# A change to a kernel

A Trainium2 kernel in Tile. Each change is traced through the code before it is run; then its result is given, and at the end why.

## The inputs

From the reference program:

~~~python
D_MODEL = 1024
BATCH = 1
SEQ = 512
DEPTH = 2
GRID_W = 64
CTX_LEN = 256
N_ADA = 9
EPS = 1e-6
NEG_INF = -1e30
ROPE_BASE = 10000.0
D_FF = ((8 * D_MODEL // 3 + 127) // 128) * 128
HEAD_DIM = 64
NA_HEADS = 4
NA_WIN_ROWS = 8
NA_WIN_COLS = 16
NA_QBLOCK_COLS = 16
NA_KBLOCK_COLS = 32
D_A = NA_HEADS * HEAD_DIM
GM_GROUPS = 4
GM_WIDTH = 64
GM_CHUNK = 128
D_B = GM_GROUPS * GM_WIDTH
DA_HEADS = 4
DA_QK_DIM = 64
DA_V_DIM = 2 * DA_QK_DIM
DA_QBLOCK = 128
D_C = DA_HEADS * DA_V_DIM
D_QK_C = DA_HEADS * 2 * DA_QK_DIM
D_MIX = D_A + D_B + D_C
SPLIT_SIZES = (D_A, D_A, D_A, D_B, D_B, D_QK_C, D_QK_C, D_C)
SPLIT_POINTS = (D_A, 2 * D_A, 3 * D_A, 3 * D_A + D_B, 3 * D_A + 2 * D_B,
                3 * D_A + 2 * D_B + D_QK_C, 3 * D_A + 2 * D_B + 2 * D_QK_C)
D_IN = 3 * D_A + 2 * D_B + 2 * D_QK_C + D_C
kernel_name = "hybrid_natten_gmlp_diffattn_dit_block"
_first_inputs = setup_inputs
_narrow_inputs = setup_inputs
~~~

The reference program's inputs, by name, type and shape:

~~~text
x: float32 [1, 512, 1024]
c: float32 [1, 1024]
ctx: float32 [1, 256, 1024]
c_ctx: float32 [1024]
w_ada: float32 [2, 1024, 9216]
b_ada: float32 [2, 9216]
ffn1_w1: float32 [2, 1024, 2816]
ffn1_w3: float32 [2, 1024, 2816]
ffn1_w2: float32 [2, 2816, 1024]
w_in: float32 [2, 1024, 2816]
w_out: float32 [2, 1024, 1024]
na_rpb: float32 [2, 4, 15, 31]
gm_ws: float32 [2, 4, 128, 128]
gm_bs: float32 [2, 4, 128]
gm_norm: float32 [2, 4, 64]
da_lq1: float32 [2, 64]
da_lk1: float32 [2, 64]
da_lq2: float32 [2, 64]
da_lk2: float32 [2, 64]
da_subln: float32 [2, 128]
ffn2_w1: float32 [2, 1024, 2816]
ffn2_w3: float32 [2, 1024, 2816]
ffn2_w2: float32 [2, 2816, 1024]
final_norm: float32 [1024]
~~~

## The kernel

This version passes the check below. Parts that the changes do not touch are left out, as marked.

~~~python
import math
from contextlib import ExitStack
import numpy as np
import concourse.bass as bass
import concourse.tile as tile
from concourse import mybir
from concourse._compat import with_exitstack
from concourse.masks import make_identity
F32 = mybir.dt.float32
F32R = mybir.dt.float32r
AF = mybir.ActivationFunctionType
ALU = mybir.AluOpType
AX = mybir.AxisListType
PSUM = bass.MemoryType.PSUM
DRAM = bass.MemoryType.DRAM
P = 128
D = 1024
NK = D // P
DFF = 2816
NF = DFF // P
LAT = 512
CTX = 256
TOK = LAT + CTX
DEPTH = 2
NH = 4
GRID = 64
EPS = 1e-6
NEG = -1e30
UB = 6
UW = UB * P
AW = 512
NADA = 9 * NK
LEAD = 2 * NK
OFF = {"qa": 0, "ka": 256, "va": 512, "ub": 768, "vb": 1024, "qd": 1280, "kd": 1792, "vd": 2304}
KC0 = [min(max(16 * j - 8, 0), GRID - 32) for j in range(4)]
CL = (0, LAT, 0)
CC = (LAT, CTX, 1)
CLA = (0, 256, 0)
CLB = (256, 256, 0)
GROUPS = [[0, 1]] + [list(range(a, a + 4)) for a in range(2, NF, 4)]
def ffn_steps():
    seq = [("up2", [0, 1])]
    nxt = 2
    for g in GROUPS:
        while nxt <= min(g[-1] + 1, NF - 1):
            seq.append(("up", [nxt]))
            nxt += 1
        seq.append(("down", g))
    return seq
def att_blocks(l):
    c0 = {n: o // P for n, o in OFF.items()}
    seq = []
    for k in range(NK):
        seq += [("win", l, 0, k, c0["va"]), ("win", l, 0, k, c0["va"] + 1)]
        seq += [("win", l, 0, k, c0["qa"]), ("win", l, 0, k, c0["ka"])]
    def nat(name, i):
        return [("win", l, 0, k, c0[name] + 2 * i + j) for k in range(NK) for j in range(2)]
    def col(name, i):
        return [("win", l, 0, k, c0[name] + i) for k in range(NK)]
    seq += nat("vb", 0) + col("ub", 0) + col("ub", 1) + col("qa", 1) + col("ka", 1)
    for h in range(NH):
        if h % 2 == 0:
            seq += nat("vd", h // 2)
        seq += col("kd", h) + col("qd", h)
    for part in (range(0, 4), range(4, NK)):
        for d in range(NK):
            seq += [("wout", l, 0, k, d) for k in part]
    return seq
def stream_order():
    order = []
    for l in range(DEPTH):
        for which in (1, 2):
            for kind, ffs in ffn_steps():
                if kind == "up2":
                    for k in range(NK):
                        for ff in ffs:
                            order += [("w1", l, which, k, ff), ("w3", l, which, k, ff)]
                elif kind == "up":
                    for w in ("w1", "w3"):
                        order += [(w, l, which, k, ffs[0]) for k in range(NK)]
                else:
                    for d in range(NK):
                        order += [("w2", l, which, ff, d) for ff in ffs]
# ... lines 84 to 86 left out
ORDER = stream_order()
POS = {b: i for i, b in enumerate(ORDER)}
NU = -(-len(ORDER) // UB)
class Weights:
    def __init__(self, nc, big, rawp, src):
        self.nc, self.big, self.rawp, self.src = nc, big, rawp, src
        self.raw, self.tiles = {}, {}
        self.dma_at = self.conv_at = self.cur = 0
        self.ahead_by = 4
    def _dma(self, u):
        while self.dma_at <= min(u, NU - 1):
            t = self.rawp.tile([P, UW], F32, name="wraw", tag="raw")
            self.nc.sync.dma_start(out=t, in_=self.src[self.dma_at])
            self.raw[self.dma_at] = t
            self.dma_at += 1
    def _conv(self, u):
        nc = self.nc
        while self.conv_at <= min(u, NU - 1):
            self._dma(self.conv_at + 2)
            raw = self.raw.pop(self.conv_at)
            t = self.big.tile([P, 2, UW], F32R, name="w", tag="T6")
            nc.scalar.activation(t[:, 0], raw, AF.Copy)
            nc.gpsimd.tensor_tensor(t[:, 1], raw, t[:, 0].bitcast(F32), ALU.subtract)
            self.tiles[self.conv_at] = t
            self.conv_at += 1
    def ahead(self, limit=None):
        if self.conv_at <= self.cur + (self.ahead_by if limit is None else limit):
            self._conv(self.conv_at)
    def get(self, key, n=1):
        i = POS[key]
        u, o = divmod(i, UB)
        self.cur = max(self.cur, u)
        self._conv(u)
        t = self.tiles[u]
        return t[:, 0, o * P : (o + n) * P], t[:, 1, o * P : (o + n) * P]
@with_exitstack
def trunk(ctx: ExitStack, tc, a, out):
    nc = tc.nc
    big = ctx.enter_context(tc.tile_pool(name="big", bufs=27))
    rawp = ctx.enter_context(tc.tile_pool(name="rawp", bufs=5))
    tmpp = ctx.enter_context(tc.tile_pool(name="tmpp", bufs=6))
    accp = ctx.enter_context(tc.tile_pool(name="accp", bufs=2))
    cst = ctx.enter_context(tc.tile_pool(name="cst", bufs=1))
    sml = ctx.enter_context(tc.tile_pool(name="sml", bufs=4))
    psA = ctx.enter_context(tc.tile_pool(name="psA", bufs=2, space=PSUM))
    psB = ctx.enter_context(tc.tile_pool(name="psB", bufs=4, space=PSUM))
    drp = ctx.enter_context(tc.tile_pool(name="drp", bufs=1, space=DRAM))
    ctx.enter_context(tc.manual_schedule())
    def t6(shape, dt, name):
        return big.tile(shape, dt, name=name, tag="T6")
    def tmp(n, name="tmp"):
        return tmpp.tile([P, n], F32, name=name, tag="tmp")
    def bank(shape=(P, 512), name="bk"):
        return psB.tile(list(shape), F32, name=name, tag="B")
    def banks(name="bks"):
        return psA.tile([P, 2, 512], F32, name=name, tag="A")
    def small(n, name):
        return sml.tile([P, n], F32, name=name, tag=name)
    def f(ap):
        return ap.bitcast(F32)
    def touch(func):
        nc.scalar.activation(spare, ones[:, 0:1], func)
    def split(hi, lo, src, scale=None):
        if scale is None:
            nc.scalar.activation(hi, src, AF.Copy)
            nc.vector.tensor_tensor(lo, src, f(hi), ALU.subtract)
        else:
            nc.scalar.activation(hi, src, AF.Copy, scale=scale)
            nc.vector.scalar_tensor_tensor(lo, src, scale, f(hi), ALU.mult, ALU.subtract)
    def mm3(o, s, m, first, last):
        nc.tensor.matmul(o, s[0], m[0], start=first, stop=False)
        nc.tensor.matmul(o, s[0], m[1], start=False, stop=False)
        nc.tensor.matmul(o, s[1], m[0], start=False, stop=last)
    def pair(t, cols, rows=slice(None)):
        return t[rows, 0, cols], t[rows, 1, cols]
    ident = cst.tile([P, P], F32, name="ident")
    make_identity(nc, ident)
    ones = cst.tile([P, P], F32, name="ones")
    nc.vector.memset(ones, 1.0)
    spare = cst.tile([P, 1], F32, name="spare")
    mhalf = cst.tile([P, 24], F32, name="mhalf")
    nc.vector.memset(mhalf, -0.5)
    cT = cst.tile([P, NK, 2], F32, name="cT")
    cpad = tmp(NK * 32, "cpad").rearrange("p (k w) -> p k w", w=32)
    nc.vector.memset(cpad, 0.0)
    sel = cst.tile([P, 2], F32, name="sel")
    nc.vector.tensor_reduce(sel, ident.rearrange("p (j w) -> p w j", w=32)[:, 0:2], AX.X, ALU.add)
    cB = cst.tile([P, 2, 2, AW], F32, name="cB")
    part = cst.tile([P, NK, 4], F32, name="part")
    bada = cst.tile([P, DEPTH, 72], F32, name="bada")
    modT = [cst.tile([P, 72, 2], F32, name=f"modT{l}") for l in range(DEPTH)]
    s1 = [cst.tile([P, 3, NK, 2], F32, name=f"s1_{l}") for l in range(DEPTH)]
    gt = [cst.tile([P, 3, NK, 2], F32, name=f"gt_{l}") for l in range(DEPTH)]
    fin = cst.tile([P, NK], F32, name="fin")
    subg = cst.tile([P, DEPTH], F32, name="subg")
    lam = cst.tile([P, DEPTH], F32, name="lam")
    nc.sync.dma_start(out=cT, in_=a["cT"])
    nc.sync.dma_start(out=bada, in_=a["badaT"])
    class Ada:
        def __init__(self):
            self.units = [(l, n) for l in range(DEPTH) for n in range(NADA)][LEAD:]
            self.at = self.dma_at = 0
            self.raw = {}
            self.done = {(0, m) for m in range(2)}
        def fetch(self, u):
            while self.dma_at <= min(u, len(self.units) - 1):
                l, n = self.units[self.dma_at]
                t = t6([P, 3, AW], F32, "araw")
                nc.sync.dma_start(out=t[:, 0:2], in_=a["wadaT"][l, n])
                self.raw[self.dma_at] = t
                self.dma_at += 1
        def unit(self):
            if self.at >= len(self.units):
                return
            l, n = self.units[self.at]
            self.fetch(self.at)
            raw = self.raw.pop(self.at)
            self.at += 1
            for v in range(2):
                for h in range(2):
                    nc.vector.tensor_tensor_reduce(
                        out=raw[:, 2],
                        in0=raw[:, h],
                        in1=cB[:, v, h],
                        op0=ALU.mult,
                        op1=ALU.add,
                        scale=1.0,
                        scalar=0.0,
                        accum_out=part[:, n % NK, 2 * v + h : 2 * v + h + 1],
                    )
            if n % NK == NK - 1:
                m = n // NK
                sums = small(2 * NK, "asum")
                halves = part.rearrange("p c (v h) -> p c v h", h=2)
                s2 = sums.rearrange("p (c v) -> p c v", v=2)
                nc.vector.tensor_tensor(s2, halves[:, :, :, 0], halves[:, :, :, 1], ALU.add)
                self.store(l, NK * m, NK, sums)
                self.done.add((l, m))
        def store(self, l, c0, n, src):
            nc.vector.tensor_tensor(
                modT[l][:, c0 : c0 + n, :],
                src.rearrange("p (c v) -> p c v", v=2),
                bada[:, l, c0 : c0 + n, None].to_broadcast([P, n, 2]),
                ALU.add,
            )
        def need(self, l, m):
            while (l, m) not in self.done:
                self.unit()
            self.derive(l, m, 0, NK)
        def derive(self, l, m, k0, n):
            src = modT[l][:, 8 * m + k0 : 8 * m + k0 + n, :]
            if m % 3 == 1:
                nc.vector.tensor_scalar(s1[l][:, m // 3, k0 : k0 + n], src, 1.0, None, ALU.add)
            elif m % 3 == 2:
                nc.vector.tensor_scalar(gt[l][:, m // 3, k0 : k0 + n], src, 1.0 if m == 5 else 0.5, None, ALU.mult)
    ada = Ada()
    W = Weights(nc, big, rawp, a["wst"])
    X = [None] * 4
    def xs(d, ch):
        return X[d // 2][:, d % 2, ch[0] : ch[0] + ch[1]]
    class Norm:
        def __init__(self, ch):
            self.ch = ch
            self.acc = accp.tile([P, ch[1]], F32, name="acc", tag="acc")
            self.n, self.sq = 0, None
        def add(self, src):
            n = self.ch[1]
            if self.n == 0:
                nc.scalar.activation(self.acc, src, AF.Square)
            else:
                sq = tmp(n, "sq")
                nc.scalar.activation(sq, src, AF.Square)
                self.push()
                self.sq = sq
            self.n += 1
        def push(self):
            if self.sq is not None:
                nc.vector.tensor_tensor(self.acc, self.acc, self.sq, ALU.add)
                self.sq = None
        def root(self, count):
            self.push()
            nt = self.ch[1] // P
            self.bc = ps = bank(name="bc")
            for t in range(nt):
                nc.tensor.matmul(ps[:, t : t + 1], self.acc[:, t * P : (t + 1) * P], ones[:, 0:1], start=True, stop=True)
            self.rs = rstd(ps[:, 0:nt], nt, count)
        def spread(self):
            spread(self.rs, self.ch[1] // P, self.bc)
    def rstd(src, n, count):
        ms = small(24, "ms")
        nc.vector.tensor_scalar(ms[:, 0:n], src, 1.0 / count, EPS, ALU.mult, ALU.add)
        rs = small(24, "rs")
        nc.gpsimd.tensor_tensor(rs[:, 0:n], ms[:, 0:n], mhalf[:, 0:n], ALU.pow)
        return rs
    def diag(rs, n, c0=0):
        dg = tmp(512, "dg")
        nc.vector.tensor_tensor(
            dg[:, 0 : n * P].rearrange("p (t q) -> p t q", q=P),
            ident[:, None, :].to_broadcast([P, n, P]),
            rs[:, c0 : c0 + n, None].to_broadcast([P, n, P]),
            ALU.mult,
        )
        return dg
    def spread(rs, n, ps):
        dg = diag(rs, n)
        nc.tensor.matmul(ps[:, 0 : n * P], ones, dg[:, 0 : n * P], start=True, stop=True)
        return ps
    def norm_gen(nm, xn, l, sub, run=NK):
        c0, n, v = nm.ch
        nm.root(D)
        yield
        nm.spread()
        yield
        sh = [modT[l][:, 24 * sub + k, v : v + 1] for k in range(NK)]
        last = None
        def low(k, val):
            hi, lo = pair(xn[k], slice(c0, c0 + n))
            nc.vector.scalar_tensor_tensor(lo, val, sh[k], f(hi), ALU.add, ALU.subtract)
        for k in range(NK):
            val = tmp(n, "val")
            nc.vector.scalar_tensor_tensor(val, xs(k, nm.ch), s1[l][:, sub, k, v : v + 1], nm.bc[:, 0:n], ALU.mult, ALU.mult)
            nc.scalar.activation(xn[k][:, 0, c0 : c0 + n], val, AF.Identity, bias=sh[k])
            if last is not None:
                low(*last)
                yield
            last = (k, val)
            if k % run == run - 1:
                low(*last)
                last = None
                yield
    def drain(g):
        for _ in g:
            pass
    class Prep:
        def __init__(self, chs, l=None, sub=None):
            self.chs, self.l, self.sub = chs, l, sub
            if l is not None:
                ada.need(l, 3 * sub)
                ada.need(l, 3 * sub + 1)
                self.xn = new_xn()
            self.gens = []
        def start(self, nm):
            nm.push()
            self.gens.append(norm_gen(nm, self.xn, self.l, self.sub))
        def tick(self, seg, step):
            for c, g in enumerate(self.gens):
                n = 0
                if len(self.chs) > 2:
                    n = step in (1, 6) if seg == c + 1 else seg == c + 2
                elif c == 0:
                    n = (0, 1, 0, 0, 1, 1, 1, 1)[step] if seg == 1 else 2
                elif seg == 2:
                    n = (0, 0, 0, 1, 0, 1, 4, 4)[step]
                for _ in range(n):
                    next(g, None)
        def finish(self, c):
            drain(self.gens[c])
    PACE, PACE0 = (0, 1, 1), (2, 1, 1)
    def up_tail(ps1, ps3, n, g, c0):
        s = tmp(n, "silu")
        nc.scalar.activation(s, ps1, AF.Silu)
        nc.vector.tensor_tensor(s, s, ps3, ALU.mult)
        hi, lo = pair(g, slice(c0, c0 + n))
        split(hi, lo, s)
    def up2_gen(l, which, ffs, ch, xn, G):
        c0, n, v = ch
        ps = [banks("up") for _ in ffs]
        touch(AF.Silu)
        for k in range(NK):
            for i, ff in enumerate(ffs):
                for w in range(2):
# ... lines 358 to 369 left out
    def up_gen(l, which, ff, ch, xn, G):
        c0, n, v = ch
        if n > 256:
            ps = banks("up")
        else:
            ps = bank((P, 2, 256), "upc")
        for w in range(2):
            for k in range(NK):
                mm3(
                    ps[:, w, 0:n],
                    W.get((("w1", "w3")[w], l, which, k, ff)),
                    pair(xn[k], slice(c0, c0 + n)),
                    k == 0,
                    k == NK - 1,
                )
                if k % 4 == 3:
                    W.ahead()
                    if w and k == NK - 1:
                        up_tail(ps[:, 0, 0:n], ps[:, 1, 0:n], n, G[ff], c0)
                    yield
    def gate_add(ps, l, sub, d, ch):
        x = xs(d, ch)
        nc.vector.scalar_tensor_tensor(x, ps, gt[l][:, sub, d, ch[2] : ch[2] + 1], x, ALU.mult, ALU.add)
    def down_gen(l, which, ffs, ch, G, nm):
        c0, n, v = ch
        sub = 0 if which == 1 else 2
        for d in range(NK):
            ps = bank(name="dn")
            for i, ff in enumerate(ffs):
                mm3(
                    ps[:, 0:n],
                    W.get(("w2", l, which, ff, d)),
                    pair(G[ff], slice(c0, c0 + n)),
                    i == 0,
                    i == len(ffs) - 1,
                )
            W.ahead()
            gate_add(ps[:, 0:n], l, sub, d, ch)
            if nm is not None:
                nm.add(xs(d, ch))
            yield
    def new_xn():
        return [t6([P, 2, TOK], F32R, "xn") for _ in range(NK)]
    def ffn(l, which, whole, prep, after, per, late=None):
        sub = 0 if which == 1 else 2
        G = {}
        W.ahead_by = 4
        xn, chs = prep.xn, prep.chs
        hooks = NF - 2 + len(GROUPS) - 1
        stop = min(ada.at + (4 if late else 0) + per[0] + (per[1] + per[2]) * hooks, len(ada.units))
        def more(n):
            for _ in range(n):
                if ada.at < stop:
                    ada.unit()
            ada.fetch(min(ada.at + 1, stop - 1))
        for kind, ffs in ffn_steps():
            if kind == "up2":
                for ff in ffs:
                    G[ff] = t6([P, 2, TOK], F32R, "g")
                for c, ch in enumerate(chs):
                    seg = len(chs) + c
                    if c == 0 or late is not None:
                        for step, _ in enumerate(up2_gen(l, which, ffs, ch, xn, G)):
                            if step < NK:
                                prep.tick(seg, step)
                            if c and step % 2:
                                more(1)
                        if c == 0 and late is not None:
                            G[2] = t6([P, 2, TOK], F32R, "g")
                            for step, _ in enumerate(up_gen(l, which, 2, ch, xn, G)):
                                prep.tick(0, step)
                    else:
                        prep.finish(c)
                        for i, ff in enumerate(ffs):
                            for step, _ in enumerate(up_gen(l, which, ff, ch, xn, G)):
                                prep.tick(seg, 4 * i + step)
                if late is not None:
                    late()
                more(per[0])
            elif kind == "up":
                begun = ffs[0] in G
                if not begun:
                    G[ffs[0]] = t6([P, 2, TOK], F32R, "g")
                for ch in whole[1:] if begun else whole:
                    drain(up_gen(l, which, ffs[0], ch, xn, G))
                    more(per[1 if ch is CL else 2])
            elif ffs[-1] < NF - 1:
                if ffs[0] == 0:
                    ada.need(l, 3 * sub + 2)
                for ch in whole:
                    drain(down_gen(l, which, ffs, ch, G, None))
                    more(per[1 if ch is CL else 2])
                for ff in ffs:
                    del G[ff]
            else:
                xn.clear()
                nxt = after()
                for c, ch in enumerate(nxt.chs):
                    nm = Norm(ch)
                    for step, _ in enumerate(down_gen(l, which, ffs, ch, G, nm)):
                        nxt.tick(c, step)
                    nxt.start(nm)
                return nxt
    class Filler:
        def __init__(self):
            self.queue, self.timed, self.done = [], [], set()
            self.cur = None
            self.credit, self.ratio = 0.0, 1.0
        def add(self, tag, gen):
            self.queue.append((tag, gen))
        def step(self):
            for t in list(self.timed):
                t[0] -= 1
# ... lines 483 to 485 left out
            if self.cur is None:
                if not self.queue:
                    return None
                self.cur = self.queue.pop(0)
            cost = next(self.cur[1], None)
            if cost is None:
                self.done.add(self.cur[0])
# ... lines 493 to 495 left out
        def until(self, tag):
            while tag not in self.done:
                self.step()
        def spend(self, cost):
            self.credit += cost * self.ratio
            while self.credit > 0:
                c = self.step()
                if c is None:
                    return
                self.credit -= c
        def later(self, n, fn):
            self.timed.append([n, fn])
        def finish(self):
            while self.step() is not None or self.timed:
                pass
    def attention(l, prep, after):
        xn = prep.xn
        both = l < DEPTH - 1
        W.ahead_by = 2
        lam_init = 0.8 - 0.6 * math.exp(-0.3 * l)
        xsave = drp.tile([4, P, 2, TOK], F32, name=f"xsave{l}")
        msave = drp.tile([4, P, 2, TOK], F32, name=f"msave{l}")
        vsave = drp.tile([LAT, 2, 256], F32, name=f"vsave{l}")
        qch = [CL, CC] if both else [CL]
        ncol = TOK if both else LAT
        F = Filler()
        def save(tile_, i):
            nc.sync.dma_start(out=msave[i, :, :, 0:ncol], in_=f(tile_[:, :, 0:ncol]))
        def cols(ch):
            return slice(ch[0], ch[0] + ch[1])
        def wkey(name, k, i=0):
            return ("win", l, 0, k, OFF[name] // P + i)
        def nat_mm(ps, tt, k, name, i):
            mm3(ps, pair(xn[k], slice(tt * P, (tt + 1) * P)), W.get(wkey(name, k, 2 * i), 2), k == 0, k == NK - 1)
        def col_mm(ps, ch, k, name, i):
            mm3(ps[:, 0 : ch[1]], W.get(wkey(name, k, i)), pair(xn[k], cols(ch)), k == 0, k == NK - 1)
        def nat_gen(name, i, tts, use):
            for tt in tts:
                ps = bank(name="nat")
                for k in range(NK):
                    nat_mm(ps[:, 0:256], tt, k, name, i)
                    if k == 4:
                        W.ahead()
                use(tt, ps[:, 0:256])
                yield 2620
        def col_gen(name, i, chs, use):
            for ch in chs:
                ps = bank(name="tp")
                for k in range(NK):
                    col_mm(ps, ch, k, name, i)
                    if k % 4 == 3:
                        W.ahead()
                        if ch is CL and k == 3:
                            yield 2590
                use(ch, ps[:, 0 : ch[1]])
                yield 2600
        stage = [t6([P, 2, 2, 256], F32R, "vst") for _ in range(2)]
        vac = t6([P, 2, 2, 256], F32R, "vac")
        qa, ka = {}, {}
        mixa, mixb, mixc = {}, {}, {}
        def va_use(tt, ps):
            dst = stage[tt // 2][:, tt % 2] if tt < 4 else vac[:, tt - 4]
            split(dst[:, 0], dst[:, 1], ps)
        def qk_use(t, scale):
            def use(ch, ps):
                c0, n, v = ch
                hi, lo = pair(t, cols(ch))
                if scale is not None and v == 0:
                    q = tmp(n, "qj")
                    r = n // GRID
                    nc.scalar.activation(
# ... lines 567 to 577 left out
        def qk_na(i):
            qa[i], ka[i] = t6([P, 2, TOK], F32R, "qa"), t6([P, 2, TOK], F32R, "ka")
            return qk_use(qa[i], 0.125), qk_use(ka[i], None)
        use_q, use_k = qk_na(0)
        for c, ch in enumerate(prep.chs):
# ... lines 583 to 623 left out
        class NaUnit:
            def __init__(self, th, j, ctxq):
                self.th, self.j, self.ctxq, self.o = th, j, ctxq, None
                self.cost = 1700 if ctxq else 3500
            def prefetch(self):
                if not self.ctxq:
                    self.bias = rawp.tile([P, 3, 256], F32, name="nbias", tag="raw")
                    nc.sync.dma_start(out=self.bias, in_=a["nab"][l, self.th, self.j])
# ... lines 632 to 674 left out
            def s0b(self):
                n = 256 if self.ctxq else 512
                rs = small(2, "nrs")
                nc.vector.reciprocal(rs, self.ss)
                for h in range(2):
                    nc.vector.tensor_scalar(self.p[h][:, 0:n], self.p[h][:, 0:n], rs[:, h : h + 1], None, ALU.mult)
            def s1(self):
                nk = 2 if self.ctxq else 4
                self.pt = [t6([P, 4, 256], F32R, "npt") for _ in range(2)]
                for k0 in range(0, nk, 2):
                    ps = bank((P, 2, 256), "nat")
                    for i in range(2):
                        for h in range(2):
                            nc.tensor.transpose(
                                ps[:, i, h * P : (h + 1) * P], self.p[h][:, (k0 + i) * P : (k0 + i + 1) * P], ident
                            )
                    split(self.pt[0][:, k0 : k0 + 2], self.pt[1][:, k0 : k0 + 2], ps)
                self.p = None
# ... lines 693 to 734 left out
        def vb_use(tt, ps):
            nc.scalar.activation(gv[:, tt], ps, AF.Gelu)
            sq = tmp(256, "gsq")
            nc.scalar.activation(sq, gv[:, tt], AF.Square)
            nc.vector.tensor_reduce(sums[:, 4 * tt : 4 * tt + 4], sq.rearrange("p (g w) -> p g w", w=64), AX.X, ALU.add)
        def ub_use(i):
            def use(ch, ps):
                nc.scalar.activation(gu[:, i, cols(ch)], ps, AF.Gelu)
            return use
        def qk1_gen():
            uq, uk = qk_na(1)
            yield from col_gen("qa", 1, qch, uq)
            yield from col_gen("ka", 1, [CL, CC], uk)
# ... lines 748 to 753 left out
        def load_windows():
            src = vsave.rearrange("(h r c) e d -> h r c (e d)", h=2, c=GRID)
            for j in range(4):
                for half in range(2):
                    i = 2 * j + half
                    for r in range(4):
                        nc.sync.dma_start(
                            out=f(vaw[i // 3][32 * r : 32 * r + 32, i % 3]).rearrange("p e d -> p (e d)"),
                            in_=src[half, r, KC0[j] : KC0[j] + 32],
                        )
        load_windows()
        rs = rstd(sums[:, 0 : 4 * nt], 4 * nt, 64)
# ... lines 766 to 806 left out
        def vd_gen(i):
            vd[i] = [t6([P, 3, 2, 256], F32R, "vd") for _ in range(2)]
            def use(tt, ps):
                dst = vd[i][tt // 3][:, tt % 3]
                split(dst[:, 0], dst[:, 1], ps)
            yield from nat_gen("vd", i, range(6), use)
# ... lines 813 to 826 left out
                def turn():
                    nc.gpsimd.tensor_tensor(sw, sw, rope[:, 1], ALU.mult)
                    nc.vector.tensor_tensor(r, r, rope[:, 0], ALU.mult)
                def add():
                    nc.vector.tensor_tensor(r, r, sw, ALU.add)
                    nc.scalar.activation(hi, r, AF.Copy)
                def low():
                    nc.vector.tensor_tensor(lo, r, f(hi), ALU.subtract)
                    store[h] = t
                    F.done.add(f"{name}{h}")
# ... lines 837 to 845 left out
        def shared_bank(name, of):
            box = {}
            def get(j):
                if of(j) not in box:
                    box[of(j)] = bank((P, 2, 256), name)
                return box[of(j)]
            return get
        units = []
# ... lines 854 to 862 left out
        first.o, units[0] = units[0].o, first
        pts, craw = {}, {}
        class DiffUnit:
            def __init__(self, h, qt, last):
                self.h, self.qt, self.last, self.ctxq = h, qt, last, qt >= 4
                self.n = 256 if self.ctxq else TOK
                self.cost = 1900 if self.ctxq else 3600
            def prefetch(self):
                pass
            def s0(self):
# ... lines 873 to 877 left out
                rows = [slice(0, 64), slice(64, 128)]
                self.e = t6([P, 2, TOK], F32, "e")
                self.ss = small(2, "dss")
                nmx = small(2, "dmx")
                parts = ((0, 0, 0), (0, 1, 1), (1, 0, 2))
                if self.ctxq:
                    ps = banks("sc")
                    for x, y, z in parts:
                        for c in range(2):
                            nc.tensor.matmul(
                                ps[:, c, 0:256], q[rows[c], x, qc], k[rows[c], y, LAT:TOK], start=z == 0, stop=z == 2
                            )
                    nc.vector.tensor_reduce(nmx, ps[:, :, 0:256], AX.X, ALU.max, negate=True)
                    for c in range(2):
                        nc.scalar.activation(
# ... lines 893 to 896 left out
                for x, y, z in parts:
                    for ks in (slice(0, LAT), slice(LAT, TOK)):
                        for c in range(2):
                            nc.tensor.matmul(pss[c][:, ks], q[rows[c], x, qc], k[rows[c], y, ks], start=z == 0, stop=z == 2)
                for c in range(2):
                    nc.vector.tensor_reduce(nmx[:, c : c + 1], pss[c][:, 0:TOK], AX.X, ALU.max, negate=True)
                    nc.scalar.activation(
                        self.e[:, c], pss[c][:, 0:TOK], AF.Exp, bias=nmx[:, c : c + 1], accum_out=self.ss[:, c : c + 1]
                    )
            def s0b(self):
                n = self.n
                rs = small(2, "drs")
                nc.vector.reciprocal(rs, self.ss)
                e0, e1 = self.e[:, 0, 0:n], self.e[:, 1, 0:n]
                nc.vector.tensor_scalar(e1, e1, rs[:, 1:2], lam[:, l : l + 1], ALU.mult, ALU.mult)
                nc.vector.scalar_tensor_tensor(e0, e0, rs[:, 0:1], e1, ALU.mult, ALU.subtract)
            def s1(self):
                key = (self.h, self.qt // 2)
                if key not in pts:
                    pts[key] = [t6([P, 6, 256], F32R, "pt") for _ in range(2)]
                hi, lo = pts[key]
                q0 = (self.qt % 2) * P
                nkt = self.n // P
                for k0 in range(0, nkt, 3):
                    m = min(3, nkt - k0)
                    ps = bank(name="dt")
                    for i in range(m):
                        nc.tensor.transpose(
                            ps[:, i * P : (i + 1) * P], self.e[:, 0, (k0 + i) * P : (k0 + i + 1) * P], ident
                        )
# ... lines 927 to 929 left out
            def s2(self):
# ... lines 931 to 936 left out
                for i, tt in enumerate(kts):
                    v = [vd[h // 2][tt // 3][:, tt % 3, e, (h % 2) * P : (h % 2) * P + P] for e in range(2)]
                    mm3(o[:, 0:256], v, (hi[:, i], lo[:, i]), i == 0, i == len(kts) - 1)
                c0 = (self.qt - 1) * P
                nc.scalar.activation(craw[h][:, c0 : c0 + 256], o[:, 0:256], AF.Copy)
                if self.last:
                    qd.pop(h)
                    kd.pop(h)
                    if h % 2:
                        vd.pop(h // 2)
                    tails.append(sub_norm(h))
        class Lazy(dict):
            def __missing__(self, i):
                self[i] = t6([P, 2, TOK], F32, "craw")
                return self[i]
        crt = Lazy()
        for h in range(NH):
            qts = ([4, 5] if both else []) + list(range(4))
            units += [DiffUnit(h, qt, qt == qts[-1]) for qt in qts]
        def sub_norm(h):
            src = craw.pop(h)
            m = t6([P, 2, TOK], F32R, "mixc")
            parts = [(0, 4)] + ([(4, 2)] if both else [])
            sqs = []
            for t0, n in parts:
                sqs.append(tmp(512, "ssq"))
                nc.scalar.activation(sqs[-1][:, 0 : n * P], src[:, t0 * P : (t0 + n) * P], AF.Square)
            yield
            st = bank(name="sst")
            for (t0, n), sq in zip(parts, sqs):
                for t in range(n):
                    nc.tensor.matmul(st[:, t0 + t : t0 + t + 1], sq[:, t * P : (t + 1) * P], ones[:, 0:1], start=True, stop=True)
            del sqs, sq
            nn = 6 if both else 4
            rs = rstd(st[:, 0:nn], nn, P)
            yield
            for t0, n in parts:
                dg = diag(rs, n, t0)
                yield
                bc = bank(name="sbc")
                nc.tensor.matmul(bc[:, 0 : n * P], ones, dg[:, 0 : n * P], start=True, stop=True)
                c = slice(t0 * P, (t0 + n) * P)
                val = tmp(512, "sval")
                nc.vector.scalar_tensor_tensor(
                    val[:, 0 : n * P], src[:, c], subg[:, l : l + 1], bc[:, 0 : n * P], ALU.mult, ALU.mult
                )
                nc.scalar.activation(m[:, 0, c], val[:, 0 : n * P], AF.Copy)
                yield
                nc.vector.tensor_tensor(m[:, 1, c], val[:, 0 : n * P], f(m[:, 0, c]), ALU.subtract)
                del val, dg
            if h % 2:
                del crt[h // 2]
            mixc[h] = m
        mixes = [None] * NK
        def reload_mixes():
            for i, k in ((0, 2), (1, 3), (2, 0), (3, 1)):
                mixes[k] = t6([P, 2, TOK], F32R, "mix")
                nc.sync.dma_start(out=f(mixes[k][:, :, 0:ncol]), in_=msave[i, :, :, 0:ncol])
            yield 0.0
        def reload_x():
            for k in range(NK):
                xn[k] = None
            for d2 in range(4):
                X[d2] = t6([P, 2, TOK], F32, "x")
                nc.sync.dma_start(out=X[d2], in_=xsave[d2])
            ada.need(l, 5)
            yield 5000.0
        def out_tile(d, ch, part):
            c0, n, v = ch
            ps = bank(name="op")
            for i, k in enumerate(part):
                mm3(ps[:, 0:n], W.get(("wout", l, 0, k, d)), pair(mixes[k], slice(c0, c0 + n)), i == 0, i == len(part) - 1)
            W.ahead()
            gate_add(ps[:, 0:n], l, 1, d, ch)
        def out_gen():
            for d in range(NK):
                for ch in qch:
                    out_tile(d, ch, range(0, 4))
                    yield 2600 if ch is CL else 1310
        F.queue.insert(len(F.queue) - 1, ("mixes", reload_mixes()))
        F.add("x", reload_x())
        F.add("outa", out_gen())
        tails = []
        N = len(units)
        fill = 104000.0 + (21000.0 if both else 0.0)
        F.ratio = 0.86 * fill / sum(u.cost for u in units)
        F.credit = 0.0
        for i in range(N + 2):
            if i + 1 < N:
                units[i + 1].prefetch()
            if i < N:
                units[i].s0()
            cost = units[min(i, N - 1)].cost
            F.spend(cost / 2)
            if 0 <= i - 2:
                units[i - 2].s2()
            F.spend(cost / 2)
            if i < N:
                units[i].s0b()
            if 0 <= i - 1 < N:
                units[i - 1].s1()
            for t in list(tails):
                if next(t, t) is t:
                    tails.remove(t)
        del vaw, vac
        while tails:
            F.step()
            for t in list(tails):
                if next(t, t) is t:
                    tails.remove(t)
        F.finish()
        del rope
        for h in range(NH):
            mixes[4 + h] = mixc[h]
        nxt = after()
        for c, ch in enumerate(nxt.chs):
            nm = Norm(ch)
            for d in range(NK):
                out_tile(d, ch, range(4, NK))
                nm.add(xs(d, ch))
                nxt.tick(c, d)
            nxt.start(nm)
        return nxt
    nc.scalar.activation(cT, cT, AF.Silu)
    nc.vector.tensor_copy(cpad[:, :, 0:2], cT)
    for d2 in range(4):
        X[d2] = t6([P, 2, TOK], F32, "x")
        nc.sync.dma_start(out=X[d2][:, :, 0:LAT], in_=a["xT"][:, 2 * d2 : 2 * d2 + 2, 0:LAT])
    first, rows, lv = {}, {}, []
    def fetch_first(c):
        first[c] = [t6([P, 2, AW], F32, "ada0") for _ in range(4)]
        for i, t in enumerate(first[c]):
            nc.sync.dma_start(out=t, in_=a["wada"][c, 2 * i : 2 * i + 2].rearrange("k p n -> p k n"))
    def first_ada(c):
        ps = bank(name="ada0ps")
        for k in range(NK):
            j = k % 4
            nc.tensor.matmul(
                ps[32 * j : 32 * j + 32],
                cpad[:, k, :],
                first[c][k // 2][:, k % 2],
                start=k < 4,
                stop=k >= 4,
                tile_position=(0, 32 * j),
            )
        del first[c]
        row = tmp(AW, "adarow")
        nc.scalar.activation(row, ps, AF.Copy)
        rows[c] = row
    def first_map(c):
        row = rows.pop(c)
        ps = bank(name="ada0t")
        for i in range(4):
            nc.tensor.matmul(ps[:, 2 * i : 2 * i + 2], row[:, i * P : (i + 1) * P], sel, start=True, stop=True)
        for m in range(2):
            ada.store(0, 8 * m + 2 * c, 2, ps[:, 4 * m : 4 * m + 4])
        ada.derive(0, 1, 2 * c, 2)
    for c in range(3):
        fetch_first(c)
        W._dma(c)
    nL, nC = Norm(CL), Norm(CC)
    for d in range(NK):
        nL.add(xs(d, CL))
    nL.push()
    xn = new_xn()
    gL, gC = norm_gen(nL, xn, 0, 0, 2), norm_gen(nC, xn, 0, 0)
    def begin():
        next(gL)
        next(gL)
        first_ada(0)
        W.ahead()
        fetch_first(3)
        W._dma(3)
        for d2 in range(4):
            nc.sync.dma_start(out=X[d2][:, :, LAT:TOK], in_=a["xT"][:, 2 * d2 : 2 * d2 + 2, LAT:TOK])
        W._dma(4)
        nc.sync.dma_start(out=cB, in_=a["cB"])
        for l in range(DEPTH):
            lv.append(tmp(256, "lv"))
            nc.sync.dma_start(out=lv[l], in_=a["lamv"][l])
        nc.sync.dma_start(out=fin, in_=a["finT"])
        nc.sync.dma_start(out=subg, in_=a["subg"])
        first_map(0)
        next(gL)
        next(gL)
        first_ada(1)
        yield
        for c in range(1, 4):
            first_map(c)
            next(gL)
            next(gL)
            yield
            if c < 3:
                first_ada(c + 1)
                yield
        for d in range(0, NK, 4):
            for e in range(d, d + 4):
                nC.add(xs(e, CC))
            yield
        nC.push()
        nc.scalar.activation(cB, cB, AF.Silu)
        yield
        yield from gC
    class First(Prep):
        def __init__(self):
            super().__init__([CL, CC])
            self.xn = xn
            self.g = begin()
            next(self.g)
        def tick(self, seg, step):
            for _ in range((1, 0, 1, 4)[step] if seg == 0 else 1):
                next(self.g, None)
        def finish(self, c):
            drain(self.g)
    def lambdas():
        for l in range(DEPTH):
            init = 0.8 - 0.6 * math.exp(-0.3 * l)
            dots = small(2, "dots")
            for i in range(2):
                pr = tmp(64, "lpr")
                nc.vector.tensor_tensor(
                    pr, lv[l][:, 128 * i : 128 * i + 64], lv[l][:, 128 * i + 64 : 128 * i + 128], ALU.mult
                )
                nc.vector.tensor_reduce(dots[:, i : i + 1], pr, AX.X, ALU.add)
            nc.scalar.activation(dots, dots, AF.Exp)
            nc.vector.scalar_tensor_tensor(lam[:, l : l + 1], dots[:, 0:1], init, dots[:, 1:2], ALU.add, ALU.subtract)
            nc.vector.tensor_scalar(subg[:, l : l + 1], subg[:, l : l + 1], 1.0 - init, None, ALU.mult)
        lv.clear()
    class Last(Prep):
        def start(self, nm):
            nm.push()
            self.gens.append(self.tail(nm))
        def tail(self, nm):
            c0, n, v = nm.ch
            nm.root(D)
            yield
            nm.spread()
            yield
            for d in range(NK):
                o = tmp(n, "o")
                nc.vector.scalar_tensor_tensor(o, xs(d, nm.ch), fin[:, d : d + 1], nm.bc[:, 0:n], ALU.mult, ALU.mult)
                nc.sync.dma_start(out=out[d * P : (d + 1) * P, c0 : c0 + n], in_=o)
                yield
    full, thirds, halves = [CL, CC], [CLA, CLB, CC], [CLA, CLB]
    prep = First()
    for l in range(DEPTH):
        last = l == DEPTH - 1
        prep = ffn(l, 1, full, prep, lambda: Prep(thirds, l, 1), *((PACE,) if l else (PACE0, lambdas)))
        prep = attention(l, prep, lambda: Prep(halves if last else thirds, l, 2))
        if last:
            prep = ffn(l, 2, [CL], prep, lambda: Last(halves), (0, 0, 0))
            for c in range(2):
                prep.finish(c)
        else:
            prep = ffn(l, 2, full, prep, lambda: Prep(thirds, l + 1, 0), PACE)
def _pack(i):
    f32 = np.float32
# ... lines 1194 to 1202 left out
    tokens = np.concatenate([i["x"][0], i["ctx"][0]], 0)
    xT = tokens.T.reshape(NK, P, TOK).transpose(1, 0, 2)
    cT = np.stack([i["c"][0], i["c_ctx"]], -1).reshape(NK, P, 2).transpose(1, 0, 2)
    lead = np.concatenate([np.r_[256 * c : 256 * c + 256, D + 256 * c : D + 256 * c + 256] for c in range(4)])
    wada = i["w_ada"][0][:, lead].reshape(NK, P, 4, AW).transpose(2, 0, 1, 3)
    wadaT = i["w_ada"].transpose(0, 2, 1).reshape(DEPTH, NADA, P, 2, AW)
    cB = np.broadcast_to(np.stack([i["c"][0], i["c_ctx"]]).reshape(1, 2, 2, AW), (P, 2, 2, AW))
    rows, kh = LAT // GRID, 8
    nab = np.zeros((DEPTH, 2, 4, P, 3, kh * 32), f32)
    r = np.arange(rows)
    dr = np.arange(kh)[None, :] - r[:, None] + 7
    for j in range(4):
# ... lines 1215 to 1220 left out
        b = np.where(inw[None, None, None, :, None, :], b, f32(NEG))
        nab[:, :, j, :, 0:2] = b.reshape(DEPTH, 2, 2, P, kh * 32).transpose(0, 1, 3, 2, 4)
    t = np.arange(LAT)
    fr = (f32(10000.0) ** (-np.arange(16, dtype=f32) / f32(16))).astype(f32)
    ang = np.concatenate([(t // GRID).astype(f32)[:, None] * fr, (t % GRID).astype(f32)[:, None] * fr], -1)
    cos, sin = np.cos(ang).T, np.sin(ang).T
    rope = np.stack([np.tile(cos, (4, 1)), np.concatenate([-sin, sin, -sin, sin], 0)], 1).astype(f32)
    gmn = np.broadcast_to(i["gm_norm"].reshape(DEPTH, 1, 256), (DEPTH, P, 256))
    wsT = i["gm_ws"].transpose(0, 3, 1, 2).reshape(DEPTH, P, 4 * P)
    bsb = np.repeat(i["gm_bs"].reshape(DEPTH, 2, 2, P), 64, axis=2).transpose(0, 2, 1, 3).reshape(DEPTH, P, 2 * P)
    lamv = np.concatenate([i["da_lq1"], i["da_lk1"], i["da_lq2"], i["da_lk2"]], -1)
    lamv = np.broadcast_to(lamv[:, None, :], (DEPTH, P, 256))
    return {
        "wst": wst.reshape(NU, P, UW),
# ... lines 1235 to 1238 left out
        "cB": cB,
        "badaT": i["b_ada"].reshape(DEPTH, 72, P).transpose(2, 0, 1),
        "nab": nab,
        "rope": rope,
# ... lines 1243 to 1249 left out
def kernel(**inputs):
# ... lines 1251 to 1254 left out
    aps = {
        k: nc.dram_tensor(f"in_{k}_dram", v.shape, mybir.dt.from_np(v.dtype), kind="ExternalInput").ap()
        for k, v in arrays.items()
    }
    out = nc.dram_tensor("out_dram", (D, LAT), F32, kind="ExternalOutput").ap()
    with tile.TileContext(nc) as tc:
        trunk(tc, aps, out)
    r = _run(nc, [{f"in_{k}_dram": v for k, v in arrays.items()}], core_ids=[0])
# ... lines 1263 to 1265 left out
~~~

## The check

Each version is built for the chip and then run in the instruction-level simulator with its race detector on. The run must end, and the outputs must be finite and agree with the reference within bounds. A version can fail by a data race, a semaphore race, a deadlock, NaN or inf, wrong values, a read of memory that it has not written, or a refusal by the build. The simulator fills memory that was never written with NaN and refuses most reads of bytes that still belong to an earlier tile. Tile gives a tile its slot at its first write; tiles of one tag take their slots in the order in which the code first writes them, while other ready work may be reordered; a deadlock over slots is found when the kernel is built.

## Change 1, to the kernel above

~~~diff
--- before.py
+++ after.py
@@ -270,8 +270,12 @@
             for t in range(nt):
                 nc.tensor.matmul(ps[:, t : t + 1], self.acc[:, t * P : (t + 1) * P], ones[:, 0:1], start=True, stop=True)
             self.rs = rstd(ps[:, 0:nt], nt, count)
+        def diag(self):
+            self.dg = diag(self.rs, self.ch[1] // P)
         def spread(self):
-            spread(self.rs, self.ch[1] // P, self.bc)
+            n = self.ch[1]
+            nc.tensor.matmul(self.bc[:, 0:n], ones, self.dg[:, 0:n], start=True, stop=True)
+            self.dg = None
     def rstd(src, n, count):
         ms = small(24, "ms")
         nc.vector.tensor_scalar(ms[:, 0:n], src, 1.0 / count, EPS, ALU.mult, ALU.add)
@@ -287,13 +291,11 @@
             ALU.mult,
         )
         return dg
-    def spread(rs, n, ps):
-        dg = diag(rs, n)
-        nc.tensor.matmul(ps[:, 0 : n * P], ones, dg[:, 0 : n * P], start=True, stop=True)
-        return ps
     def norm_gen(nm, xn, l, sub, run=NK):
         c0, n, v = nm.ch
         nm.root(D)
+        yield
+        nm.diag()
         yield
         nm.spread()
         yield
@@ -332,11 +334,11 @@
             for c, g in enumerate(self.gens):
                 n = 0
                 if len(self.chs) > 2:
-                    n = step in (1, 6) if seg == c + 1 else seg == c + 2
+                    n = step in (1, 4, 6) if seg == c + 1 else seg == c + 2
                 elif c == 0:
-                    n = (0, 1, 0, 0, 1, 1, 1, 1)[step] if seg == 1 else 2
+                    n = (0, 1, 0, 1, 1, 1, 1, 1)[step] if seg == 1 else 2
                 elif seg == 2:
-                    n = (0, 0, 0, 1, 0, 1, 4, 4)[step]
+                    n = (0, 0, 0, 1, 1, 1, 4, 4)[step]
                 for _ in range(n):
                     next(g, None)
         def finish(self, c):
@@ -416,7 +418,7 @@
         W.ahead_by = 4
         xn, chs = prep.xn, prep.chs
         hooks = NF - 2 + len(GROUPS) - 1
-        stop = min(ada.at + (4 if late else 0) + per[0] + (per[1] + per[2]) * hooks, len(ada.units))
+        stop = min(ada.at + (6 if late else 0) + per[0] + (per[1] + per[2]) * hooks, len(ada.units))
         def more(n):
             for _ in range(n):
                 if ada.at < stop:
@@ -438,6 +440,8 @@
                             G[2] = t6([P, 2, TOK], F32R, "g")
                             for step, _ in enumerate(up_gen(l, which, 2, ch, xn, G)):
                                 prep.tick(0, step)
+                                if step % 2 == 0:
+                                    more(1)
                     else:
                         prep.finish(c)
                         for i, ff in enumerate(ffs):
@@ -1103,6 +1107,7 @@
     def begin():
         next(gL)
         next(gL)
+        next(gL)
         first_ada(0)
         W.ahead()
         fetch_first(3)
@@ -1144,7 +1149,7 @@
             self.g = begin()
             next(self.g)
         def tick(self, seg, step):
-            for _ in range((1, 0, 1, 4)[step] if seg == 0 else 1):
+            for _ in range((1, 1, 1, 4)[step] if seg == 0 else 1):
                 next(self.g, None)
         def finish(self, c):
             drain(self.g)
@@ -1169,6 +1174,8 @@
         def tail(self, nm):
             c0, n, v = nm.ch
             nm.root(D)
+            yield
+            nm.diag()
             yield
             nm.spread()
             yield
~~~

### Trace

1. Hunks in order.
 - `Norm.diag` and `Norm.spread`: `self.dg` (tag `tmp`, 6 slots) now lives across a yield; PSUM bank `self.bc` as before.
 - Function `spread(rs, n, ps)` goes; `norm_gen` gains one yield.
 - `Prep.tick`: step counts for the extra yield.
 - `stop`: 4 becomes 6 for the first `ffn`.
 - `ffn`, early `up_gen(l, which, 2, ...)` on CL: `more(1)` after steps 0 and 2. This touches tag `T6` (27 slots) through `Ada.fetch`, the SP queue, VectorE, `cB` and `part`.
 - `begin`: one more `next(gL)`. `First.tick`: (1,0,1,4) becomes (1,1,1,4). `Last.tail`: one more yield.

2. Name check. Inside `def diag(self)`, the call `diag(self.rs, self.ch[1] // P)` resolves to the function in `trunk`, since class scope does not enter a method's closure. It returns a [P,512] F32 tile; `spread` reads columns 0 to n, exactly those written (n = 128·nt). Operands and shapes equal the old ones, and the matmul output stays within one bank. No remaining printed line calls the removed function.

3. Are the generators stepped far enough? With three chunks: root at step 1, diag at 4, spread at 6, then eight steps in the next segment. With `run=8` the loop needs eight advances (the first covers k=0,1 and the eighth does low(7)), so it completes. With two chunks, c=0 gets six advances in segment 1, ending with `finish`; c=1 gets 1,1,1,4,4 = root, diag, spread, eight. In `begin`, three `next(gL)` give root, diag, spread, and the later pairs are as before.

4. Does the longer life of `dg` exhaust `tmp`? In the three-chunk case steps 5 and 6 allocate one `sq` each, the earlier one being consumed by `push`. In the first `ffn`, `lv` holds two slots and perhaps `cpad` a third; `dg` makes four, and nothing from `tmp` is allocated between steps 1 and 2 of `up_gen`, whose `silu` tile comes at step 3 after the spread. `tmp` fits.

5. Does the new early `more(1)` read `cB` before `nc.scalar.activation(cB, cB, AF.Silu)`? `First.__init__` runs to the first yield. Eight ticks during CL's `up2_gen`: map 1, ada 2, map 2, ada 3, map 3, nC adds, nC adds, then Silu on tick 8. That needs eight yields from `up2_gen`, which is partly left out, though the guard `if step < NK` fits it. `up_gen` then starts with root, so Silu is traced before the first unit, and Tile's dependency on `cB` orders the rest.

6. `part` and `units`: unit 0 is (0, 16), n % 8 = 0, and the fold still happens at n % 8 = 7. Doing two units earlier changes no values. `stop` grows by two to match.

7. Slots of `T6`: what is live when the added fetches run? X takes 4, `xn` 8, and G[0], G[1] 2 (written in the tails of `up2_gen`). `first` is used up by `first_ada(3)`. Weight units: CL's `up2` covers 32 blocks and ff 2 covers 16, 48 in all, which is units 0 to 7. The CC pass reads all of them again through `W.get`, so none is released before CC's matmuls.

8. How many weight units are converted? `up_gen` calls `W.ahead()` four times; `up2_gen`'s calls are in left-out lines. With one call per k, `conv_at` runs from 1 after `begin` to 9 after k=7. Step 0 of `up_gen` (cur 5) makes 10, step 1 (cur 6) makes 11, step 2 (cur 7) makes 12, and step 3 stops, as 12 > 7 + 4. Before the change, at G[2]'s first write: 4 + 8 + 3 + 12 = 27, exactly `bufs=27`. The old `araw` tiles came only at CC's step 1, whose matmuls free unit 0.

9. After the change, first writes in order: W9, araw0, araw1, araw2 (`more` fetches to `ada.at + 1`), W10, W11, araw3, G[2].
 - After step 0: 4 + 8 + 2 + 10 + 3 = 27.
 - W10 takes araw0's slot after unit 0.
 - W11 finds 4 + 8 + 2 + 11 + 2 = 27 and needs araw1. Unit 1 on VectorE is traced just after it; it depends on nothing from W11, so this resolves.
 - araw3 (`fetch(3)` with `ada.at` = 2) finds 4 + 8 + 2 + 12 + 1 = 27: full.

10. Who can release a slot for araw3, and then G[2]? Unit 2, which frees araw2, is traced in CC's pass at `if c and step % 2: more(1)`. Before it on VectorE stands G[2]'s low half from `split`, which needs ScalarE's write of the high half, which needs G[2]'s slot, and that comes after araw3 in the tag's order. The other source is W0, freed by CC's matmuls. Those need `xn`'s CC columns, written by ScalarE and VectorE in the ticks after step 3, behind the same blocked G[2] writes. The Trainium skill's PSUM page gives ScalarE and VectorE strict FIFO queues. In traced order this is a cycle: araw3 → unit 2 or W0 → G[2] → araw3.

11. Could reordering open it? Unit 2's data is loaded, so hoisting it above G[2]'s low half would free araw2, and unit 3 would free another. `tc.manual_schedule()` is entered, which suggests traced order per engine, but its rules are not printed. If `up2_gen` made no ahead calls, the weights would be at most 10 at G[2], giving 4 + 8 + 3 + 10 + 2 = 27, which fits. The exact 27 of step 8 favours the tight count.

12. Remaining places: `Last` with halves gets six advances for c=0 and is then drained by `prep.finish`; no slot of `T6` is added there. The bank `bc` lives from root to the last `val` as before.

13. Forecast: values and names hold. The one serious fault is the early `araw` tiles, which push `T6` to 29 wanted against 27 before CC's pass can free weights. A slot deadlock at build is expected, with uncertainty from the left-out `up2_gen` lines.

Verdict before the run: it deadlocks (chance of passing: 29 in 100).

### Result

The version deadlocked.

~~~text
DeadlockException: Deadlock detected!
Tile araw_577 (needed by I-578, InstDMACopy from kernel.py::195) is waiting for a slot of tag 'T6' of pool 'big' (bufs=27); all of that tag's slots are held by araw_534, g_260, g_261, w_207, w_277, w_308, w_336, w_369, w_397, w_430, w_456, w_485, w_516, w_550, w_569, x_114, x_116, x_118, x_120, xn_176, xn_177, xn_178, xn_179, xn_180, xn_181, xn_182, xn_183.
If the tiles on a line above must be live at the same time, raise bufs= for their tag or give some of them another tag.
  line 1267, in kernel: with tile.TileContext(nc) as tc:
~~~

## Trying a fix

Steps 9 and 10 found it: `araw_577` is araw3, and the 27 holders are 4 `x`, 8 `xn`, 2 `g`, 12 `w` and `araw_534`, araw2. The early `more(1)` also prefetches; before CC's pass only the unit's own tile fits, so the repair drops that prefetch.

~~~diff
--- before.py
+++ after.py
@@ -442,5 +442,5 @@
                                 prep.tick(0, step)
                                 if step % 2 == 0:
-                                    more(1)
+                                    ada.unit()
                     else:
                         prep.finish(c)
~~~

`ada.unit()` fetches only its own tile. At step 2 the count is 4 + 8 + 2 + 12 + 1 = 27; unit 1 then frees araw1, and `G[2]` makes 27 again. CC's step 1 fetches three tiles, as in the passing version. The first `ffn` ends with 57 units done and one tile ahead, against 55 and one. The remaining risk is the left-out part of `up2_gen` and slot timing at an exactly full pool. Chance of passing: 85 in 100.

The patched version deadlocked.

~~~text
DeadlockException: Deadlock detected!
Tile w_8258 (needed by I-8259, InstActivation from kernel.py::108) is waiting for a slot of tag 'T6' of pool 'big' (bufs=27); all of that tag's slots are held by araw_4571, craw_7101, e_8191, kd_7772, kd_8040, mix_8216, mix_8218, mix_8220, mix_8222, mixc_7643, pt_8178, pt_8179, qd_7949, rope_6149, vd_7374, vd_7375, w_7999, w_8056, w_8241, xn_4632, xn_4633, xn_4634, xn_4635, xn_4636, xn_4637, xn_4638, xn_4639.
If the tiles on a line above must be live at the same time, raise bufs= for their tag or give some of them another tag.
  line 1267, in kernel: with tile.TileContext(nc) as tc:
~~~

### A second try, on top of the first

The first fault is gone; the build now stops in `attention`, a second fault which that deadlock hid. `w_8258` needs a slot, and `araw_4571` is among the 27 holders. The first forecast's count of 55 missed `ada.need(l, 3 * sub + 2)`. In the passing version six units plus one CC hook leave unit 7 for that call; 49 hooks follow in all, since `G[2]` skips one CL hook. So 6 + 49 + 1 = 56 equals `stop`, with no tile left. With the change, eight units plus one cover unit 7 already: 8 + 49 = 57, but `stop` is 6 + 2 + 50 = 58. The last `more` therefore fetches unit 57, and that tile sits unused through `attention`. `stop` must be at most 57, so its 6 becomes 5; the early units stay.

~~~diff
--- before.py
+++ after.py
@@ -419,5 +419,5 @@
         xn, chs = prep.xn, prep.chs
         hooks = NF - 2 + len(GROUPS) - 1
-        stop = min(ada.at + (6 if late else 0) + per[0] + (per[1] + per[2]) * hooks, len(ada.units))
+        stop = min(ada.at + (5 if late else 0) + per[0] + (per[1] + per[2]) * hooks, len(ada.units))
         def more(n):
             for _ in range(n):
~~~

With `stop` at 57 the last `more` brings `ada.at` to 57 and fetches nothing, so `attention` starts without an `araw` tile, as in the passing version. The second `ffn` goes from 57 to 107 in 50 hooks, again exactly its `stop`; the third is capped at 128 units. Unit 56 only fills column 0 of `part`, whose fold comes later. The left-out attention lines and its full pool remain a small risk. Chance of passing: 89 in 100.

The patched version passed the check.

The run confirms both edits together; it was not on a chip, and `stop` at 57 was not run alone. The patch cures both faults and gives up the early prefetch and one unit of the allowance. "The last `more` therefore fetches unit 57" is false: the one before it does. Four units in CC's `up2_gen` rest on left-out lines. `hooks` still counts the CL hook that `whole[1:] if begun` skips.

## Why change 1 failed

A tile takes its slot at its first write, and tiles of one tag are first written in code order, as the section on the check states. So a prefetch may enter a full tag only if some release does not wait on a later first write of that tag. The early `more(1)` broke this, because its release stood behind `G[2]`. Before the change the first `araw` came in CC's pass, after `G[2]` had taken the 27th slot.

The second rule is that a prefetch bounded by `stop` leaves a tile behind whenever `stop` exceeds the units that are run. Nothing in `attention` uses that tile, so its slot is lost where that tag is full. Before the change `ada.need(l, 3 * sub + 2)` ran the unit that the skipped hook lacked, and the totals met. Two units run earlier left that call nothing to do, so `stop` may grow by one, not two.

On a chip. The build stops while the instructions are being ordered, so no program exists and nothing reaches a chip.

The trace in hindsight. The forecast was right. Steps 8 to 10 decided it: the first message bears out their count of twelve weights and one `araw` in a full pool.

Step 6 is false in "`stop` grows by two to match": 57 units are run, so it could grow by one at most. Step 13's "one serious fault" is false for the same reason, as the second run shows.

Step 3 is false in "c=0 gets six advances in segment 1, ending with `finish`". For the two-chunk `Prep`, `ffn` calls `prep.finish(c)` only in the else branch, so for c=1; c=0 goes on at two advances per step in `up2_gen`.

Step 8 rested on the left-out `up2_gen` lines for one `W.ahead()` per k; the message confirms its total. Step 11's doubt about reordering is settled: the ordering did not open the cycle.

To carry over. When a fetch from a shared slot tag is moved earlier, list every live tile of that tag at the new point, including prefetched weights. Then check that some release waits neither on that fetch nor on a later first write of that tag, and recount the bound on the prefetch so that no fetched tile is left unused where that tag is full.
